# A change to a kernel

A Trainium2 kernel in raw Bass. Each change is traced through the code before it is run; then its result is given, and at the end why.

## The inputs

From the reference program:

~~~python
D_MODEL = 1024
BATCH = 1
SEQ = 256
DEPTH = 2
CHUNK = 64
N_MIXERS = 2
N_A_LAYERS = (DEPTH + 1) // 2
N_B_LAYERS = DEPTH // 2
EPS = 1e-6
RET_HEADS = 4
RET_QK_DIM = D_MODEL // RET_HEADS
RET_V_DIM = 2 * RET_QK_DIM
RET_V_WIDTH = RET_HEADS * RET_V_DIM
RET_IN_WIDTH = 2 * D_MODEL + 2 * RET_V_WIDTH
ROPE_BASE = 10000.0
SGU_BLOCK = 128
SGU_GROUPS = 8
SGU_FFN = 6 * D_MODEL
SGU_HALF = SGU_FFN // 2
SGU_GROUP_DIM = SGU_HALF // SGU_GROUPS
PEER_HEADS = 8
PEER_NKEYS = 128
PEER_EXPERTS = PEER_NKEYS * PEER_NKEYS
PEER_KEY_DIM = 256
PEER_HALF = PEER_KEY_DIM // 2
PEER_TOPK = 16
PEER_TOKEN_BLOCK = 128
DEPTH_2 = 1
MEM_LEN = 256
ATT_WIDTH = D_MODEL // 2
HEAD_DIM = 64
N_ATT_HEADS = ATT_WIDTH // HEAD_DIM
CONV_WIDTH = D_MODEL - ATT_WIDTH
CONV_K = 3
DILATED_PATTERNS = ((128, 1), (512, 4), (2048, 16))
N_MEM_HEADS = 4
MEM_HEAD_DIM = D_MODEL // N_MEM_HEADS
D_FF = 4 * D_MODEL
NORM_EPS = 1e-6
NEG_INF = -1e30
IN_COLS = 3 * ATT_WIDTH + 3 * CONV_WIDTH
def setup_inputs(seed=0):
    out = dict(first_inputs(seed))
    for name, value in second_inputs(seed + 1).items():
        if name != "x":
            out[name + "_2"] = value
    return out
def setup_inputs(seed=0):
    import zlib
    import numpy as np
    out = dict(_drawn_inputs(seed))
    spreads = {}
    factors = {'sgu_b_in': 4.619,
     'sgu_ln_g': 4.043,
     'sgu_ln_b': 7.774,
     'g_mix_2': 3.757,
     'g_attn_out_2': 8.0,
     'g_conv_out_2': 8.0,
     'g_xattn_2': 8.0,
     'g_mem_2': 8.0,
     'g_mlp_2': 4.993,
     'g_final_2': 2.736}
    for name, (base, spread) in spreads.items():
        noise = np.random.default_rng([zlib.crc32(name.encode()), seed]).standard_normal(out[name].shape)
        drawn = base * np.exp(spread * noise) if base else spread * noise
        out[name] = __import__('jax').numpy.asarray(drawn.astype(out[name].dtype))
    for name, factor in factors.items():
        out[name] = (out[name] * factor).astype(out[name].dtype)
    return out
~~~

## The kernel

This version passes the check below. Parts that the changes do not touch are left out, as marked.

~~~python
from contextlib import ExitStack
import numpy as np
import concourse.bass as bass
from concourse import mybir
F32 = mybir.dt.float32
F32R = mybir.dt.float32r
BF16 = mybir.dt.bfloat16
I32 = mybir.dt.int32
U32 = mybir.dt.uint32
ALU = mybir.AluOpType
ACT = mybir.ActivationFunctionType
AX_X = mybir.AxisListType.X
P = 128
D = 1024
S = 256
TT = S // P
KD = D // P
# ... lines 18 to 20 left out
RET_QK = D // RET_HEADS
# ... lines 22 to 25 left out
PEER_HEADS = 8
TOPK = 16
NKEYS = 128
EXPERTS = NKEYS * NKEYS
PICKS = PEER_HEADS * TOPK
UNITS = TT * PEER_HEADS
HEADS = 8
HD = 64
MEM_HEADS = 4
NEG = -1e30
LOWEST = -3.0e38
R = 4
# ... lines 38 to 48 stand in the diff
PI_SAFE = 3.1415925
# ... lines 50 to 61 left out
    return out
# ... lines 63 to 68 stand in the diff
    out = [("ada", l, c) for l in range(2) for c in range(12)]
    out += [("ret_in", c) for c in range(12)] + [("ret_y", h) for h in range(RET_HEADS)] + [("ret_out", c) for c in range(2)]
    out += [("query", 0, c) for c in range(4)] + [("peer", 0, t) for t in range(TT)]
# ... lines 72 to 79 left out
def small_in_order():
    def turned(n):
# ... lines 82 to 92 stand in the diff
    out += turned(5) + [("attT", 0)]
# ... lines 94 to 100 left out
def two_blocks(nc, w, out):
    MATS = matrices(w)
    blocks, first_block_of = [], {}
# ... lines 104 to 109 left out
    SMALL = small_in_order()
    ends_sum, mat_ends = {}, {}
    for (name, _, kt, ns) in MATS:
        for n in ns:
            label = name + (n - 6 if name == ("sgu_v",) else n,)
            last = first_block_of[name + (n,)] + kt // BK - 1
# ... lines 116 to 121 stand in the diff
        def sem(name):
            return ctx.enter_context(nc.semaphore(name))
        mod_base = (nc.sbuf_base + 31) // 32 * 32
        mod = sb("mod", [P, 2, 3, D])
        ring_base = (nc.sbuf_base + 31) // 32 * 32
        ring = sb("ring", [P, R, BK, BN])
        arena_base = (nc.sbuf_base + 31) // 32 * 32
# ... lines 129 to 134 stand in the diff
        gain = sb("gain", [P, 2, D])
        ident = sb("ident", [P, P])
# ... lines 137 to 146 left out
        def at(name, offset, *shape, dt=F32):
            assert offset + int(np.prod(shape)) <= ARENA, name
            return nc.alloc_sbuf_tensor_at(name, [P, *shape], dt, offset=arena_base + 4 * offset)[:]
        hT_high, hT_low = at("hT_high", 0, KD, S, dt=F32R), at("hT_low", 2048, KD, S, dt=F32R)
        hT = (hT_high, hT_low)
        m_row, m_gain = at("m_row", 0, 2, 6, D), at("m_gain", 16384, 4, D)
        c_high, c_low, c_full = at("c_high", 12288, KD, P, dt=F32R), at("c_low", 13312, KD, P, dt=F32R), at("c_full", 14336, KD, P)
        r_qT, r_kT = at("r_qT", 4096, KD, S), at("r_kT", 6144, KD, S)
# ... lines 155 to 167 stand in the diff
        p_ij, p_ijf, p_eq = at("p_ij", 23168, 2, TOPK, dt=U32), at("p_ijf", 23200, 2, TOPK), at("p_eq", 23232, 2, 256)
# ... lines 169 to 177 stand in the diff
        s_bs, s_wsT = at("s_bs", 19456, GROUPS, P), at("s_wsT", 20480, GROUPS, P)
        s_ws, s_wsum = at("s_ws", 21504, GROUPS, P), at("s_wsum", 21504, GROUPS, P)
        m_h = nc.alloc_sbuf_tensor_at("m_h", [P, TT, D], F32, offset=mod_base)[:]
# ... lines 181 to 196 left out
        pair = [ctx.enter_context(nc.psum_tensor(f"pair{i}", [P, 2, 512], F32)) for i in range(3)]
        small = [ctx.enter_context(nc.psum_tensor(f"small{i}", [P, 512], F32)) for i in range(2)]
        w_in = [sem(f"w_in{i}") for i in range(R)]
        w_high, w_low = sem("w_high"), sem("w_low")
# ... lines 201 to 204 left out
        small_ready = sem("small_ready")
# ... lines 206 to 209 left out
        gain_used = sem("gain_used")
        c_ready, ones_ready = sem("c_ready"), sem("ones_ready")
        x_ready, root_ready, h_ready = sem("x_ready"), sem("root_ready"), sem("h_ready")
        rows_ready, spilled, mod_used = sem("rows_ready"), sem("spilled"), sem("mod_used")
        kv_ready, kv_taken, mem_gain_in = sem("kv_ready"), sem("kv_taken"), sem("mem_gain_in")
        mod_in = [sem("mod_in0"), sem("mod_in1")]
        m_gain_in = sem("m_gain_in")
        rope_ang, rope_raw, rope_ready = sem("rope_ang"), sem("rope_raw"), sem("rope_ready")
        scores_ready = sem("scores_ready")
# ... lines 219 to 228 stand in the diff
        mem_in, hyb_in = sem("mem_in"), sem("hyb_in")
        sq_ready, cms_ready, croot_ready, mcv_ready = sem("sq_ready"), sem("cms_ready"), sem("croot_ready"), sem("mcv_ready")
        smax_ready, e_ready, p_ready = sem("smax_ready"), sem("e_ready"), sem("p_ready")
        arow_ready = sem("arow_ready")
        relu_ready, a_ready, a_low = sem("relu_ready"), sem("a_ready"), sem("a_low")
        out_ready, out_done = sem("out_ready"), sem("out_done")
        dve_step, act_step, pool_step = sem("dve_step"), sem("act_step"), sem("pool_step")
        conv_in_ready = sem("conv_in_ready")
        def own(eng, step):
            count, pending = [0], {}
            def did(ins, signal=step, value=None):
                if signal is step:
                    count[0] += 1
                    value = count[0]
                ins.then_inc(signal, 1)
                pending[signal.name] = (signal, value)
            def settle():
                for signal, value in pending.values():
                    eng.wait_ge(signal, value)
                pending.clear()
            return did, settle
        def wait_block_free(eng, old):
            if old in ends_sum:
                which, value = ends_sum[old]
                eng.wait_ge(kv_ready if which == "kv" else sum_ready, value)
            else:
                eng.wait_ge(w_used, old + 1 - sum(e <= old for e in ends_sum))
        def block_after(mat, n):
            return min(mat_ends[mat + (n,)][0] + 2, limit - 1)
        def taken_sum(name):
            i = SUM[name]
            return sum_taken[i % 3], i // 3 + 1
        def taken_small(name):
            i = SMALL[name]
            return small_taken[i % 2], i // 2 + 1
        def sum_of(name):
            return pair[SUM[name] % 3]
# ... lines 266 to 271 stand in the diff
        def _(sp):
            with nc.allow_non_contiguous_dma(reason="one vector of 1024"):
                sp.dma_start(col[:, 0:KD], w["c"][0].rearrange("(k p) -> p k", p=P)).then_inc(c_in, 16)
            for i in range(limit):
                if i >= R:
                    wait_block_free(sp, i - R)
                sp.dma_start(ring[:, i % R], blocks[i]).then_inc(w_in[i % R], 16)
# ... lines 279 to 281 left out
                if i == 3:
                    sp.dma_start(ident[:], w["ident"]).then_inc(cst_in, 16)
# ... lines 284 to 288 left out
        def _(pool):
            def load_gain(n, row):
# ... lines 291 to 319 stand in the diff
                pool.wait_ge(conv_in_ready, 1)
# ... lines 321 to 323 left out
                for tap in (1, 2):
# ... lines 325 to 328 left out
                    did(G.tensor_tensor(b_cv, b_cv, b_sq, ALU.add))
                    settle()
                pool.wait_ge(*taken_sum(("w_in", 3)))
# ... lines 332 to 339 stand in the diff
                pool.dma_start(mod[:, n % 2], bc(spill[n // 2:n // 2 + 1, 3 * (n % 2):3 * (n % 2) + 3, :], [P, 3, D]))\
# ... lines 341 to 349 left out
            load_mod(2)
# ... lines 351 to 357 stand in the diff
                    convolution()
                load_gain(n, row.rearrange("(a d) -> a d", a=1))
        @block.tensor
        def _(pe):
# ... lines 362 to 365 left out
            def open_small(name):
                i = SMALL[name]
                if i >= 2:
# ... lines 369 to 375 stand in the diff
                open_sum(name)
                acc = sum_of(name)
                order = k_order(mat, kt)
                for step, kb in enumerate(order):
# ... lines 380 to 382 left out
                    for t in range(TT):
                        for k in range(BK):
                            kk = kb * BK + k
                            a_high, a_low = tile_of(lhs[0], kk, t), tile_of(lhs[1], kk, t)
                            for j, (a, b) in enumerate(((a_high, high), (a_high, low), (a_low, high))):
                                mm = nc.tensor.matmul(acc[:, t, :], a, b[:, k, :],
# ... lines 389 to 391 left out
            def columns_product(name, mat, n, rhs, kt=KD, before=None):
                open_sum(name)
                acc = sum_of(name)
                for kb in range(kt // BK):
                    if before:
                        before(kb)
                    i = first_block_of[mat + (n,)] + kb
                    high, low = split(i)
                    for nt in range(4):
                        for k in range(BK):
                            kk = kb * BK + k
                            n_tile = slice(nt * P, (nt + 1) * P)
                            for j, (a, b) in enumerate(((high, rhs[0]), (high, rhs[1]), (low, rhs[0]))):
                                mm = nc.tensor.matmul(acc[:, nt // 2, nt % 2 * S:(nt % 2 + 1) * S], a[:, k, n_tile], b[:, kk, :],
                                                      start=(kk == 0 and nt % 2 == 0 and j == 0), stop=(kk == kt - 1 and j == 2),
                                                      skip_group_check=True)
                    mm.then_inc(sum_ready if kb == kt // BK - 1 else w_used, 1)
# ... lines 409 to 427 left out
            def retention():
# ... lines 429 to 456 left out
                def turn_head(h):
                    pe.wait_ge(yg_ready, h + 1)
                    for b in (2 * h, 2 * h + 1):
                        name = ("ygT", b)
                        open_small(name)
                        for q in range(4):
                            t, f = q % 2, 2 * b + q // 2
                            mm = nc.tensor.transpose(small_of(name)[:, q * P:(q + 1) * P], r_g[:, t, f * P:(f + 1) * P], ident[:])
                        mm.then_inc(small_ready, 1)
                def next_head(kb):
                    if kb + 1 < RET_HEADS:
                        turn_head(kb + 1)
                    for b in (2 * kb, 2 * kb + 1):
                        pe.wait_ge(*taken_small(("ygT", b)))
                turn_head(0)
                rows_product(("ret_out", 0), ("ret_out",), 0, r_ygT, 16, next_head)
# ... lines 473 to 508 stand in the diff
                    if h == 0:
# ... lines 510 to 525 stand in the diff
                    wait_hT(6)
# ... lines 527 to 530 left out
                acc = pair[kv_pair]
# ... lines 532 to 662 left out
                def scores(h):
                    name = ("matt", h)
                    open_sum(name)
                    acc = sum_of(name)
                    for t in range(TT):
                        for e in range(2):
                            mm = nc.tensor.matmul(acc[:, t, 0:S], n_qT[:, 2 * h + e, t * P:(t + 1) * P],
                                                  m_kT[:, 2 * h + e, :], start=(e == 0), stop=(e == 1))
                    mm.then_inc(sum_ready, 1)
# ... lines 672 to 716 left out
            for l in range(2):
                for c in range(12):
# ... lines 719 to 723 left out
                    for kb in range(2):
                        i = first_block_of[("ada", l, c)] + kb
                        high, low = split(i)
                        for k in range(BK):
                            kk = kb * BK + k
                            for j, (a, b) in enumerate(((c_high, high), (c_high, low), (c_low, high))):
                                mm = nc.tensor.matmul(sum_of(name)[:, 0, :], a[:, kk, :], b[:, k, :],
# ... lines 731 to 740 left out
# ... lines 741 to 753 stand in the diff
            def low_of(dst, high, full, name=None, signal=(dve_step, None)):
# ... lines 755 to 869 left out
            def retention():
# ... lines 871 to 908 left out
                for c in range(2):
# ... lines 910 to 1021 stand in the diff
# ... lines 1022 to 1263 left out
        def _(act):
            did, settle = own(act, act_step)
            A = nc.scalar
            split_blocks = [0]
# ... lines 1268 to 1277 stand in the diff
                raised[0] += 1
                did(A.activation(dst, full, ACT.Copy), t_high, raised[0])
# ... lines 1280 to 1293 left out
            def take_small(name, dst, src):
                act.wait_ge(small_ready, SMALL[name] + 1)
                did(A.activation(dst, src, ACT.Copy), *taken_small(name))
            def take_sum(name, dst, func=ACT.Copy):
                act.wait_ge(sum_ready, SUM[name] + 1)
                did(A.activation(dst, sum_of(name)[:, :, :], func), *taken_sum(name))
# ... lines 1300 to 1305 stand in the diff
                        act.wait_ge(rope_ang, 1)
                        did(A.activation(r_sin, r_ang, ACT.Sin), rope_raw, 1)
# ... lines 1308 to 1333 left out
# ... lines 1334 to 1385 stand in the diff
                act.dma_start(s_vbias, bc(w["sgu_b_in"][0:1, HALF:2 * HALF], [P, HALF])).then_inc(sgu_in, 16)
                act.dma_start(s_bs.rearrange("p g i -> p (g i)"), bc(w["sgu_b_s"].rearrange("a g i -> a (g i)"), [P, GROUPS * P])).then_inc(sgu_in, 16)
# ... lines 1388 to 1419 left out
                for b in range(CU // 2):
                    act.wait_ge(us_ready, b + 1)
# ... lines 1422 to 1427 stand in the diff
                norm_root(4, x)
# ... lines 1429 to 1431 left out
                act.dma_start(b_ga, bc(w["g_attn_out_2"].rearrange("(a d) -> a d", a=1), [P, 512])).then_inc(hyb_in, 16)
# ... lines 1433 to 1437 left out
                def exponentials(h):
                    act.wait_ge(smax_ready, h + 1)
                    for t, (a, b) in enumerate(((0, P), (P, 384))):
                        sm = b_sm[:, h % 2, a:b]
                        did(A.activation(sm, sm, ACT.Exp, bias=hp[h % 2][:, 2 + t:3 + t], scale=HD ** -0.5), e_ready, 2 * h + t + 1)
# ... lines 1443 to 1474 left out
                def exponentials(h):
                    act.wait_ge(smax_ready, HEADS + h + 1)
                    if h >= 2:
                        act.wait_ge(*taken_small(("mattT", h - 2)))
                    for t in range(TT):
                        did(A.activation(n_p[:, h % 2, t, :], sum_of(("matt", h))[:, t, 0:S], ACT.Exp, bias=hp[h % 2][:, 2 + t:3 + t],
                                         scale=256 ** -0.5, accum_out=hp[h % 2][:, 4 + t:5 + t]), e_ready, 2 * (HEADS + h) + t + 1)
# ... lines 1482 to 1538 left out
def shape_constants():
# ... lines 1540 to 1553 left out
    half = RET_QK // 2
# ... lines 1555 to 1562 left out
def kernel(**inputs):
    import concourse.bacc as bacc
    from concourse.bass_utils import run_bass_kernel_spmd
# ... lines 1566 to 1571 stand in the diff
    out = nc.dram_tensor("out", (1, S, D), F32, kind="ExternalOutput").ap()
    two_blocks(nc, w, out)
    return run_bass_kernel_spmd(nc, [arrays], core_ids=[0]).results[0]["out"]
~~~

## The check

Each version is built for the chip and then run in the instruction-level simulator with its race detector on. The run must end, and the outputs must be finite and agree with the reference within bounds. A version can fail by a data race, a semaphore race, a deadlock, NaN or inf, wrong values, a read of memory that it has not written, or a refusal by the build. The simulator fills memory that was never written with NaN and refuses most reads of bytes that still belong to an earlier tile. The race detector takes semaphore waits and drains, with what follows from them, as order. Queue order serves between TensorE's matmuls and transposes, except in the row-tile case below; on another engine it does not order a compute instruction's write after an earlier compute instruction's read, whatever the distance. It also counts as data races, when nothing orders them, two engines on one PSUM bank and 32-partition quadrant, reads included; two matmuls from different row tiles of one tiling mode into one bank and quadrant; and two Pool instructions in which different Q7 cores both read or both write the same 16 partitions, the cores being counted from each operand's start partition. A wait on an engine's compute instruction covers its earlier compute instructions. Most reads of SBUF or PSUM bytes last written under another tensor's name are refused, padding included.

## Change 1, to the kernel above

~~~diff
--- before.py
+++ after.py
@@ -38,11 +38,12 @@
 RH = 4
 BN = 512
 BK = 4
-U_SLOTS = 4
-V_SLOTS = 8
-V_LAG = 3
+ROW_SLOTS = 10
+DOTS = 16
+DIAGS = 4
+STEPS = 16
+LEAD = 7
 CONV_AT = 4
-GROUP = 4
 TWO_PI_1 = 6.28125
 TWO_PI_2 = 0.0019350051879882812
 TWO_PI_3 = float(2 * np.pi - 6.28125 - 0.0019350051879882812)
@@ -63,6 +64,17 @@
 def k_order(mat, kt):
     order = list(range(kt // BK))
     return order[::-1] if mat == ("w_out",) else order
+def pick_slots():
+    at = [[s % ROW_SLOTS for s in range(TT * PICKS)],
+          [s % 8 for s in range(TT * PICKS // 2 + 32)] + [s % ROW_SLOTS for s in range(TT * PICKS // 2 - 32)]]
+    before, held = [], {}
+    for l in range(2):
+        row = []
+        for s, slot in enumerate(at[l]):
+            row.append(held.get(slot))
+            held[slot] = l * TT * PICKS + s
+        before.append(row)
+    return at, before
 def numbered(names):
     return {name: i for i, name in enumerate(names)}
 def sums_in_order():
@@ -82,11 +94,11 @@
         return [("hT", n, t, g) for t in range(TT) for g in range(2)]
     out = turned(0) + [("ret_s", h) for h in range(RET_HEADS)] + [("ygT", b) for b in range(8)]
     for l in range(2):
-        out += [("keysT", l, b) for b in range(4)] + turned(1 + 2 * l)
-        out += [("scores", l, 0)]
+        out += turned(1 + 2 * l)
+        out += [("scores", l, c, t) for c in range(3) for t in range(TT)]
         if l == 1:
             out += turned(6)
-        out += [("scores", l, i) for i in range(1, UNITS)]
+        out += [("scores", l, 3, t) for t in range(TT)]
         if l == 0:
             out += turned(2) + [("wsT", b) for b in range(2)] + [("ws_sum", b) for b in range(2)]
             out += [("mixed", b) for b in range(CU // 2)]
@@ -116,6 +128,10 @@
             ends_sum[last] = ("kv", n + 1) if name == ("mem_kv",) else ("sum", SUM[label] + 1)
             mat_ends[name + (n,)] = [first_block_of[name + (n,)] + kt // BK - 1]
     limit = len(blocks)
+    kv_first = first_block_of[("mem_kv", 0)]
+    high_at = [i % 2 if kv_first <= i < kv_first + 8 else i % RH for i in range(limit)]
+    high_before = [max((j for j in range(i) if high_at[j] == high_at[i]), default=None) for i in range(limit)]
+    SLOT, SLOT_BEFORE = pick_slots()
     with ExitStack() as ctx:
         def sb(name, shape, dt=F32):
             return ctx.enter_context(nc.sbuf_tensor(name, shape, dt))
@@ -129,6 +145,7 @@
         ARENA = 24832
         arena = sb("arena", [P, ARENA])
         ring_low = nc.alloc_sbuf_tensor_at("ring_low", [P, R, BK, BN], F32R, offset=ring_base)
+        high_base = (nc.sbuf_base + 31) // 32 * 32
         ring_high = sb("ring_high", [P, RH, BK, BN], F32R)
         x = sb("x", [P, TT, D])
         gain_base = (nc.sbuf_base + 31) // 32 * 32
@@ -155,13 +172,16 @@
         r_ygT = (at("r_yg_high", 4096, 16, S, dt=F32R), at("r_yg_low", 8192, 16, S, dt=F32R))
         r_v, r_h, r_g = at("r_v", 8192, TT, 2048), at("r_h", 4096, TT, D), at("r_g", 12288, TT, 2048)
         r_sT, r_decay = at("r_sT", 16384, RET_HEADS, 384), at("r_decay", 17920, RET_HEADS, 384)
-        r_cos, r_sin, r_tmp = at("r_cos", 19456, S), at("r_sin", 19712, S), at("r_tmp", 19968, 2, 512)
-        r_turn, r_int = at("r_turn", 19968, S), at("r_int", 20224, S, dt=I32)
-        r_pos, r_ang = at("r_pos", 22016, S, dt=I32), at("r_ang", 22272, S)
-        p_qT, p_keysT, p_keys = at("p_qT", 4096, 16, S), at("p_keysT", 8192, 16, P), at("p_keys", 14336, 16, P)
-        u_buf, v_buf = at("u_buf", 10240, U_SLOTS, D), at("v_buf", 14336, V_SLOTS, D)
+        r_cos, r_sin, r_tmp = at("r_cos", 19456, S), at("r_sin", 19712, S), at("r_tmp", 22528, 2, 512)
+        r_turn, r_int = at("r_turn", 23552, S), at("r_int", 23808, S, dt=I32)
+        r_pos, r_ang = at("r_pos", 24064, S, dt=I32), at("r_ang", 24320, S)
+        p_s, p_qT, p_keysT = at("p_s", 4096, TT, 2048), at("p_qT", 18432, 2, 4, S), at("p_keysT", 20480, 16, P)
+        arena_rows = [at(f"uv{i}", 8192 + 2048 * i, 2, D) for i in range(6)]
+        low_rows = [at(f"uv_low{i}", 2048 * i, 2, D) for i in range(2)]
+        high_rows = [nc.alloc_sbuf_tensor_at(f"uv_high{i}", [P, 2, D], F32, offset=high_base + 8192 * (2 + i))[:] for i in range(2)]
+        uv_rows = [arena_rows + low_rows + high_rows, arena_rows + high_rows + low_rows]
         p_h = nc.alloc_sbuf_tensor_at("p_h", [P, TT, D], F32, offset=gain_base)[:]
-        p_tmp = at("p_tmp", 0, D)
+        p_tmp = at("p_tmp", 4096, D)
         p_row, p_top, p_pos = at("p_row", 22528, 2, NKEYS), at("p_top", 22784, 2, TOPK), at("p_pos", 22816, 2, TOPK, dt=U32)
         p_posf = at("p_posf", 22848, 2, TOPK)
         p_cand, p_best, p_at = at("p_cand", 22880, TOPK, TOPK), at("p_best", 23136, TOPK), at("p_at", 23152, TOPK, dt=U32)
@@ -169,9 +189,8 @@
         p_i, p_ef, p_d, p_e = (at("p_i", 23744, 2, TOPK), at("p_ef", 23776, TOPK), at("p_d", 23792, TOPK),
                                at("p_e", 23808, TOPK))
         p_idx, p_gate = at("p_idx", 23824, PICKS, dt=I32), at("p_gate", 23952, PICKS)
-        p_z, p_dot, p_act, p_w = (at("p_z", 24080, 8), at("p_dot", 24088, 2, GROUP), at("p_act", 24096, 2, GROUP),
-                                  at("p_w", 24104, 2, GROUP))
-        p_iota, p_diag = at("p_iota", 24112, TOPK), at("p_diag", 24128, 4, P)
+        p_z, p_dot, p_act, p_w = at("p_z", 24080, 8), at("p_dot", 24088, DOTS), at("p_act", 24104, DOTS), at("p_w", 24120, DOTS)
+        p_iota, p_diag = at("p_iota", 24136, TOPK), at("p_diag", 24160, DIAGS, P)
         s_u, s_v, s_h = at("s_u", 4096, CU, S), at("s_v", 10240, TT, HALF), at("s_h", 10240, TT, D)
         s_us = (at("s_us_high", 4096, CU, S, dt=F32R), at("s_us_low", 10240, TT, CU, P, dt=F32R))
         s_vbias, s_t = at("s_vbias", 16384, HALF), at("s_t", 16384, 12, S)
@@ -219,10 +238,9 @@
         y_sq, y_ms, y_root, yg_ready = sem("y_sq"), sem("y_ms"), sem("y_root"), sem("yg_ready")
         keys_in, iota_in = sem("keys_in"), sem("iota_in")
         best_ready, exp_ready, idx_ready = sem("best_ready"), sem("exp_ready"), sem("idx_ready")
-        u_in = [sem(f"u_in{i}") for i in range(U_SLOTS)]
-        v_in = [sem(f"v_in{i}") for i in range(V_SLOTS)]
-        u_used, v_used = sem("u_used"), sem("v_used")
-        act_ready, weight_ready, diag_ready = sem("act_ready"), sem("weight_ready"), sem("diag_ready")
+        uv_in = [sem(f"uv_in{i}") for i in range(ROW_SLOTS)]
+        dot_ready, diag_ready, uv_used = sem("dot_ready"), sem("diag_ready"), sem("uv_used")
+        choice_step = sem("choice_step")
         sgu_in, ws_zero = sem("sgu_in"), sem("ws_zero")
         v_raw, v_gelu, v_ms, v_root, v_ready = (sem(n) for n in ("v_raw", "v_gelu", "v_ms", "v_root", "v_ready"))
         us_ready, us_done = sem("us_ready"), sem("us_done")
@@ -266,6 +284,12 @@
         def small_of(name):
             return small[SMALL[name] % 2]
         kv_pair = (SUM[("peer", 1, 1)] + 1) % 3
+        landed = {}
+        loads = [0] * ROW_SLOTS
+        for l in range(2):
+            for s in range(TT * PICKS):
+                loads[SLOT[l][s]] += 1
+                landed[l, s] = (uv_in[SLOT[l][s]], 16 * loads[SLOT[l][s]])
         block = ctx.enter_context(nc.Block())
         bc = lambda ap, shape: ap.broadcast_to(shape)
         @block.sync
@@ -291,29 +315,20 @@
                 if n >= 2:
                     pool.wait_ge(gain_used, n - 1)
                 pool.dma_start(gain[:, n % 2, :], bc(row, [P, D])).then_inc(gain_in[n % 2], 16)
-            def gather_u(l, t, k):
-                s = (l * TT + t) * PICKS + k
-                if k % TOPK == 0:
-                    pool.wait_ge(idx_ready, s // TOPK + 1)
-                if s >= U_SLOTS:
-                    pool.wait_ge(u_used, s - U_SLOTS + 1)
-                nc.gpsimd.indirect_dma_start(u_buf[:, s % U_SLOTS, :], None, experts_u,
-                                             bass.IndirectOffsetOnAxis(ap=p_idx[:, k:k + 1], axis=0))\
-                    .then_inc(u_in[s % U_SLOTS], 16)
-            def gather_v(l, t, k):
-                s = (l * TT + t) * PICKS + k
-                if s >= V_SLOTS:
-                    pool.wait_ge(v_used, s - V_SLOTS + 1)
-                nc.gpsimd.indirect_dma_start(v_buf[:, s % V_SLOTS, :], None, experts_v,
-                                             bass.IndirectOffsetOnAxis(ap=p_idx[:, k:k + 1], axis=0))\
-                    .then_inc(v_in[s % V_SLOTS], 16)
             def gathers(l):
-                picks = [(l, t, k) for t in range(TT) for k in range(PICKS)]
-                for n in range(len(picks) + V_LAG):
-                    if n < len(picks):
-                        gather_u(*picks[n])
-                    if n >= V_LAG:
-                        gather_v(*picks[n - V_LAG])
+                for s in range(TT * PICKS):
+                    if s % TOPK == 0:
+                        pool.wait_ge(idx_ready, l * UNITS + s // TOPK + 1)
+                    if s == 5:
+                        pool.wait_ge(small_ready, SMALL[("scores", l, 3, TT - 1)] + 1)
+                    if l == 1 and SLOT[l][s] >= 8:
+                        pool.wait_ge(kv_ready, 4)
+                    if SLOT_BEFORE[l][s] is not None:
+                        pool.wait_ge(uv_used, SLOT_BEFORE[l][s] + 1)
+                    k = s % PICKS
+                    nc.gpsimd.indirect_dma_start(uv_rows[l][SLOT[l][s]].rearrange("p a d -> p (a d)"), None, experts,
+                                                 bass.IndirectOffsetOnAxis(ap=p_idx[:, k:k + 1], axis=0))\
+                        .then_inc(landed[l, s][0], 16)
             def convolution():
                 G = nc.gpsimd
                 did, settle = own(pool, pool_step)
@@ -332,8 +347,7 @@
                 did(G.tensor_tensor(b_cv, b_cv, b_bgT, ALU.mult))
                 settle()
                 did(G.tensor_tensor(b_sq, b_cv, b_cv, ALU.mult), sq_ready, 1)
-            experts_u = w["peer_u"].rearrange("l e d -> (l e) d")
-            experts_v = w["peer_v"].rearrange("l e d -> (l e) d")
+            experts = w["peer_uv"].rearrange("l e a d -> (l e) (a d)")
             def load_mod(n):
                 if n >= 2:
                     pool.wait_ge(mod_used, n - 1)
@@ -351,7 +365,7 @@
             gathers(0)
             load_mod(3)
             gathers(1)
-            pool.wait_ge(u_used, 2 * TT * PICKS)
+            pool.wait_ge(dot_ready, 2 * TT * PICKS)
             rows = (w["norm_final"], w["g_mix_2"], w["g_xattn_2"], w["g_mlp_2"], w["g_final_2"])
             for n, row in enumerate(rows):
                 if n == 4:
@@ -369,7 +383,7 @@
                     pe.wait_ge(small_taken[i % 2], i // 2)
             def split(i):
                 pe.wait_ge(w_low, i + 1)
-                return ring_high[:, i % RH], ring_low[:, i % R]
+                return ring_high[:, high_at[i]], ring_low[:, i % R]
             def tile_of(lhs, k, t):
                 return lhs[:, t, k, :] if len(lhs.shape) == 4 else lhs[:, k, t * P:(t + 1) * P]
             def rows_product(name, mat, n, lhs, kt, before=None):
@@ -473,36 +487,29 @@
                 rows_product(("ret_out", 1), ("ret_out",), 1, r_ygT, 16)
             def peer(l):
                 n = 1 + 2 * l
-                pe.wait_ge(keys_in, 16 * (l + 1))
-                for b in range(4):
-                    name = ("keysT", l, b)
-                    open_small(name)
-                    for q in range(4):
-                        mm = nc.tensor.transpose(small_of(name)[:, q * P:(q + 1) * P], p_keys[:, 4 * b + q, :], ident[:])
-                    mm.then_inc(small_ready, 1)
                 turn_rows(n, p_h)
-                for b in range(4):
-                    pe.wait_ge(*taken_small(("keysT", l, b)))
-                def scores(i):
-                    t, h = divmod(i, PEER_HEADS)
-                    name = ("scores", l, i)
-                    pe.wait_ge(*taken_sum(("query", l, h // 2)))
-                    open_small(name)
-                    for p in range(2):
-                        mm = nc.tensor.matmul(small_of(name)[:, p * P:(p + 1) * P], p_qT[:, 2 * h + p, t * P:(t + 1) * P],
-                                              p_keysT[:, 2 * h + p, :], start=True, stop=True)
-                    mm.then_inc(small_ready, 1)
+                def scores(c):
+                    pe.wait_ge(keys_in, 16 * (l + 1))
+                    pe.wait_ge(*taken_sum(("query", l, c)))
+                    for t in range(TT):
+                        name = ("scores", l, c, t)
+                        open_small(name)
+                        for q in range(4):
+                            mm = nc.tensor.matmul(small_of(name)[:, q * P:(q + 1) * P], p_qT[:, c % 2, q, t * P:(t + 1) * P],
+                                                  p_keysT[:, 4 * c + q, :], start=True, stop=True)
+                        mm.then_inc(small_ready, 1)
                 columns_product(("query", l, 0), ("query", l), 0, hT, before=parts_of_hT(n))
                 scores(0)
-                for c in range(1, 4):
-                    columns_product(("query", l, c), ("query", l), c, hT)
+                columns_product(("query", l, 1), ("query", l), 1, hT)
+                columns_product(("query", l, 2), ("query", l), 2, hT)
+                scores(1)
+                columns_product(("query", l, 3), ("query", l), 3, hT)
+                scores(2)
                 if l == 1:
                     turn_rows(6, m_h)
-                scores(1)
+                scores(3)
                 for i in range(UNITS):
                     t, h = divmod(i, PEER_HEADS)
-                    if i + 2 < UNITS:
-                        scores(i + 2)
                     if l == 1 and i < 8:
                         memory_block(i // 2, i % 2)
                     name = ("peer", l, t)
@@ -510,16 +517,16 @@
                         open_sum(name)
                     acc = sum_of(name)
                     for k in range(h * TOPK, (h + 1) * TOPK):
-                        s = (l * TT + t) * PICKS + k
-                        pe.wait_ge(diag_ready, s + 1)
-                        pe.wait_ge(v_in[s % V_SLOTS], 16 * (s // V_SLOTS + 1))
+                        s = t * PICKS + k
+                        n = l * TT * PICKS + s
+                        pe.wait_ge(diag_ready, n + 1)
+                        v = uv_rows[l][SLOT[l][s]][:, 1, :]
                         for half in range(2):
-                            mm = nc.tensor.matmul(acc[:, half, :], p_diag[:, s % 4, :],
-                                                  v_buf[:, s % V_SLOTS, half * 512:(half + 1) * 512],
+                            mm = nc.tensor.matmul(acc[:, half, :], p_diag[:, n % DIAGS, :], v[:, half * 512:(half + 1) * 512],
                                                   start=(k == 0), stop=(k == PICKS - 1))
-                        mm.then_inc(v_used, 1)
+                        mm.then_inc(uv_used, 1)
                     if h == PEER_HEADS - 1:
-                        pe.wait_ge(v_used, (l * TT + t + 1) * PICKS)
+                        pe.wait_ge(uv_used, (l * TT + t + 1) * PICKS)
                         pe.sem_inc(sum_ready, 1)
             def memory_block(c, kb):
                 if c == 0 and kb == 0:
@@ -741,13 +748,14 @@
         @block.vector
         def _(dve):
             did, settle = own(dve, dve_step)
+            chose, chose_before = own(dve, choice_step)
             V = nc.vector
             split_blocks = [0]
             def lows(upto):
                 while split_blocks[0] <= upto:
                     i = split_blocks[0]
                     dve.wait_ge(w_high, i + 1)
-                    did(V.tensor_tensor(ring_low[:, i % R], ring[:, i % R], ring_high[:, i % RH].bitcast(F32), ALU.subtract),
+                    did(V.tensor_tensor(ring_low[:, i % R], ring[:, i % R], ring_high[:, high_at[i]].bitcast(F32), ALU.subtract),
                         w_low, i + 1)
                     split_blocks[0] += 1
             lowered = [0]
@@ -910,112 +918,103 @@
                     lows(block_after(("ret_out",), c))
                     add_product(("ret_out", c), c, r_tmp[:, :, :], mod[:, 0, 2, :])
                 sublayer_done()
-            def first_level(l, t, h):
-                name = ("scores", l, t * PEER_HEADS + h)
-                dve.wait_ge(small_ready, SMALL[name] + 1)
-                for p in range(2):
-                    srow, rest = small_of(name)[:, p * P:(p + 1) * P], p_row[:, p, :]
-                    top, pos = p_top[:, p, :], p_pos[:, p, :]
-                    did(V.max(top[:, 0:8], srow))
-                    settle()
-                    did(V.max_index(pos[:, 0:8], top[:, 0:8], srow))
-                    settle()
-                    did(V.match_replace(rest, top[:, 0:8], srow, LOWEST), *(taken_small(name) if p else (dve_step, None)))
-                    settle()
-                    did(V.max(top[:, 8:16], rest))
-                    settle()
-                    did(V.max_index(pos[:, 8:16], top[:, 8:16], rest))
-                settle()
-            def second_level(l, t, h):
+            def choose(l, i, step):
+                t, h = divmod(i, PEER_HEADS)
+                unit = l * UNITS + i
                 sq = [P, TOPK, TOPK]
-                did(V.tensor_copy(p_posf, p_pos))
-                did(V.tensor_tensor(p_cand, bc(p_top[:, 0, :].unsqueeze(2), sq), bc(p_top[:, 1, :].unsqueeze(1), sq), ALU.add))
-                settle()
                 cand = p_cand.rearrange("p a b -> p (a b)")
-                did(V.max(p_best[:, 0:8], cand))
-                settle()
-                did(V.max_index(p_at[:, 0:8], p_best[:, 0:8], cand))
-                settle()
-                did(V.match_replace(cand, p_best[:, 0:8], cand, LOWEST))
-                settle()
-                did(V.max(p_best[:, 8:16], cand))
-                settle()
-                did(V.max_index(p_at[:, 8:16], p_best[:, 8:16], cand))
-                settle()
-                did(V.tensor_scalar(p_d, p_best, p_best[:, 0:1], None, ALU.subtract), best_ready, (l * TT + t) * 8 + h + 1)
-            def choose(l, t, h):
-                sq = [P, TOPK, TOPK]
-                did(V.tensor_scalar(p_ij[:, 0, :], p_at, 4, None, ALU.logical_shift_right))
-                did(V.tensor_scalar(p_ij[:, 1, :], p_at, 15, None, ALU.bitwise_and))
-                settle()
-                did(V.tensor_copy(p_ijf, p_ij))
-                settle()
-                for p in range(2):
-                    eq = p_eq[:, p, :].rearrange("p (a b) -> p a b", b=TOPK)
-                    did(V.tensor_tensor(eq, bc(p_ijf[:, p, :].unsqueeze(2), sq), bc(p_iota.unsqueeze(1), sq), ALU.is_equal))
-                settle()
-                for p in range(2):
-                    eq = p_eq[:, p, :].rearrange("p (a b) -> p a b", b=TOPK)
-                    did(V.tensor_tensor(eq, eq, bc(p_posf[:, p, :].unsqueeze(1), sq), ALU.mult))
-                settle()
-                did(V.tensor_reduce(p_i.rearrange("p a b -> p (a b)"), p_eq.rearrange("p a (b c) -> p (a b) c", c=TOPK), AX_X, ALU.add))
-                settle()
-                did(V.tensor_scalar(p_ef, p_i[:, 0, :], float(NKEYS), float(l * EXPERTS), ALU.mult, ALU.add))
-                settle()
-                did(V.tensor_tensor(p_idx[:, h * TOPK:(h + 1) * TOPK], p_ef, p_i[:, 1, :], ALU.add),
-                    idx_ready, (l * TT + t) * 8 + h + 1)
-            def gates(l, t, h):
-                unit = (l * TT + t) * 8 + h
-                dve.wait_ge(exp_ready, unit + 1)
-                did(V.tensor_reduce(p_z[:, 0:1], p_e, AX_X, ALU.add))
-                settle()
-                did(V.reciprocal(p_z[:, 1:2], p_z[:, 0:1]))
-                settle()
-                did(V.tensor_scalar(p_gate[:, h * TOPK:(h + 1) * TOPK], p_e, p_z[:, 1:2], None, ALU.mult))
-                settle()
-            def group(l, t, q):
-                for k in range(q * GROUP, (q + 1) * GROUP):
-                    s = (l * TT + t) * PICKS + k
-                    dve.wait_ge(u_in[s % U_SLOTS], 16 * (s // U_SLOTS + 1))
-                    ub = u_buf[:, s % U_SLOTS, :]
-                    did(V.tensor_tensor_reduce(out=ub, in0=ub, in1=p_h[:, t, :], scale=1.0, scalar=0.0, op0=ALU.mult,
-                                               op1=ALU.add, accum_out=p_dot[:, q % 2, k % GROUP:k % GROUP + 1]), u_used, s + 1)
-                n = (l * TT + t) * (PICKS // GROUP) + q
-                dve.wait_ge(act_ready, n + 1)
-                did(V.tensor_tensor(p_w[:, q % 2, :], p_act[:, q % 2, :], p_gate[:, q * GROUP:(q + 1) * GROUP], ALU.mult),
-                    weight_ready, n + 1)
+                rows = [p_s[:, t, h * 256 + p * P:h * 256 + (p + 1) * P] for p in range(2)]
+                eqs = [p_eq[:, p, :].rearrange("p (a b) -> p a b", b=TOPK) for p in range(2)]
+                chose_before()
+                if step == 0:
+                    dve.wait_ge(*taken_small(("scores", l, h // 2, t)))
+                    for p in range(2):
+                        chose(V.max(p_top[:, p, 0:8], rows[p]))
+                elif step == 1:
+                    for p in range(2):
+                        chose(V.max_index(p_pos[:, p, 0:8], p_top[:, p, 0:8], rows[p]))
+                elif step == 2:
+                    for p in range(2):
+                        chose(V.match_replace(p_row[:, p, :], p_top[:, p, 0:8], rows[p], LOWEST))
+                elif step == 3:
+                    for p in range(2):
+                        chose(V.max(p_top[:, p, 8:16], p_row[:, p, :]))
+                elif step == 4:
+                    for p in range(2):
+                        chose(V.max_index(p_pos[:, p, 8:16], p_top[:, p, 8:16], p_row[:, p, :]))
+                elif step == 5:
+                    chose(V.tensor_copy(p_posf, p_pos))
+                    chose(V.tensor_tensor(p_cand, bc(p_top[:, 0, :].unsqueeze(2), sq), bc(p_top[:, 1, :].unsqueeze(1), sq), ALU.add))
+                elif step == 6:
+                    chose(V.max(p_best[:, 0:8], cand))
+                elif step == 7:
+                    chose(V.max_index(p_at[:, 0:8], p_best[:, 0:8], cand))
+                elif step == 8:
+                    chose(V.match_replace(cand, p_best[:, 0:8], cand, LOWEST))
+                elif step == 9:
+                    chose(V.max(p_best[:, 8:16], cand))
+                elif step == 10:
+                    chose(V.tensor_scalar(p_d, p_best, p_best[:, 0:1], None, ALU.subtract), best_ready, unit + 1)
+                    chose(V.max_index(p_at[:, 8:16], p_best[:, 8:16], cand))
+                elif step == 11:
+                    chose(V.tensor_scalar(p_ij[:, 0, :], p_at, 4, None, ALU.logical_shift_right))
+                    chose(V.tensor_scalar(p_ij[:, 1, :], p_at, 15, None, ALU.bitwise_and))
+                elif step == 12:
+                    chose(V.tensor_copy(p_ijf, p_ij))
+                elif step == 13:
+                    for p in range(2):
+                        chose(V.tensor_tensor(eqs[p], bc(p_ijf[:, p, :].unsqueeze(2), sq), bc(p_iota.unsqueeze(1), sq), ALU.is_equal))
+                    dve.wait_ge(exp_ready, unit + 1)
+                    chose(V.tensor_reduce(p_z[:, 0:1], p_e, AX_X, ALU.add))
+                elif step == 14:
+                    for p in range(2):
+                        chose(V.tensor_tensor(eqs[p], eqs[p], bc(p_posf[:, p, :].unsqueeze(1), sq), ALU.mult))
+                    chose(V.reciprocal(p_z[:, 1:2], p_z[:, 0:1]))
+                elif step == 15:
+                    chose(V.tensor_reduce(p_i.rearrange("p a b -> p (a b)"), p_eq.rearrange("p a (b c) -> p (a b) c", c=TOPK), AX_X, ALU.add))
+                    chose(V.tensor_scalar(p_gate[:, h * TOPK:(h + 1) * TOPK], p_e, p_z[:, 1:2], None, ALU.mult))
+                    chose_before()
+                    chose(V.tensor_scalar(p_ef, p_i[:, 0, :], float(NKEYS), float(l * EXPERTS), ALU.mult, ALU.add))
+                    chose_before()
+                    chose(V.tensor_tensor(p_idx[:, h * TOPK:(h + 1) * TOPK], p_ef, p_i[:, 1, :], ALU.add), idx_ready, unit + 1)
+            def dot(l, s):
+                dve.wait_ge(*landed[l, s])
+                n = l * TT * PICKS + s
+                u = uv_rows[l][SLOT[l][s]][:, 0, :]
+                V.tensor_tensor_reduce(out=u, in0=u, in1=p_h[:, s // PICKS, :], scale=1.0, scalar=0.0, op0=ALU.mult, op1=ALU.add,
+                                       accum_out=p_dot[:, n % DOTS:n % DOTS + 1]).then_inc(dot_ready, 1)
             def peer(l):
                 n = 1 + 2 * l
                 dve.wait_ge(mod_in[1], 16 * (l + 1))
                 norm(n, x, p_h, mod[:, 1, 1, :], mod[:, 1, 0, :])
                 lows_hT(n)
                 lows(block_after(("query", l), 0))
-                dve.wait_ge(iota_in, 16 * (l + 1))
-                units = [divmod(i, PEER_HEADS) for i in range(UNITS)]
-                first_level(l, 0, 0)
-                second_level(l, 0, 0)
-                choose(l, 0, 0)
-                lows(block_after(("query", l), 1))
-                gates(l, 0, 0)
-                for c in range(2, 4):
+                dve.wait_ge(iota_in, 16)
+                for step in range(STEPS):
+                    choose(l, 0, step)
+                for c in range(1, 3):
                     lows(block_after(("query", l), c))
+                settle()
                 if l == 1:
                     norm(6, m_h, m_h, m_row_gain)
                     lows_hT(6)
+                    lows(kv_first + 1)
+                    settle()
                 for i in range(UNITS):
-                    t, h = units[i]
-                    nxt = units[i + 1] if i + 1 < UNITS else None
-                    if l == 1 and i < 8:
-                        lows(min(first_block_of[("mem_kv", 0)] + i + 2, limit - 1))
-                    for g in range(4):
-                        group(l, t, h * 4 + g)
-                        if g == 0 and nxt:
-                            first_level(l, *nxt)
-                            second_level(l, *nxt)
-                        if g == 1 and nxt:
-                            choose(l, *nxt)
-                        if g == 3 and nxt:
-                            gates(l, *nxt)
+                    for k in range(TOPK):
+                        dot(l, i * TOPK + k)
+                        late = LEAD + 2
+                        if i == 0 and k < STEPS // 2:
+                            choose(l, 1, 2 * k)
+                            choose(l, 1, 2 * k + 1)
+                        if 0 < i < UNITS - 1 and k < late:
+                            choose(l, i + 1, k + LEAD)
+                        if i + 2 < UNITS and k >= late:
+                            choose(l, i + 2, k - late)
+                        if k == late and l == 1 and i < 8:
+                            lows(min(kv_first + i + 2, limit - 1))
+                        if k == late and l == 0 and i == 1:
+                            lows(block_after(("query", l), 3))
                     if i == PEER_HEADS:
                         add_experts(l, 0)
                 add_experts(l, 1)
@@ -1268,10 +1267,10 @@
             def highs(upto):
                 while split_blocks[0] <= upto:
                     i = split_blocks[0]
-                    if i >= RH:
-                        wait_block_free(act, i - RH)
+                    if high_before[i] is not None:
+                        wait_block_free(act, high_before[i])
                     act.wait_ge(w_in[i % R], 16 * (i // R + 1))
-                    did(A.activation(ring_high[:, i % RH], ring[:, i % R], ACT.Copy), w_high, i + 1)
+                    did(A.activation(ring_high[:, high_at[i]], ring[:, i % R], ACT.Copy), w_high, i + 1)
                     split_blocks[0] += 1
             raised = [0]
             def high_of(dst, full):
@@ -1300,6 +1299,7 @@
             def columns(t):
                 return t.rearrange("p (a b) t -> p a (b t)", b=2)
             def retention():
+                load_keys(0)
                 for c in range(4):
                     highs(block_after(("ret_in",), c))
                     if c == 0:
@@ -1334,52 +1334,68 @@
                 yg_high(RET_HEADS - 1)
                 for c in range(2):
                     highs(block_after(("ret_out",), c))
+            def load_keys(l):
+                act.dma_start(p_keysT, w["keys_turned"][l]).then_inc(keys_in, 16)
             def peer(l):
                 n = 1 + 2 * l
                 act.wait_ge(x_ready, NORM[n] + 1)
-                act.dma_start(p_keys, w["peer_sub_keys"][l].rearrange("h p k d -> k (h p) d")).then_inc(keys_in, 16)
+                if l == 0:
+                    act.dma_start(p_iota, bc(w["iota"], [P, TOPK])).then_inc(iota_in, 16)
                 if l == 1:
                     act.dma_start(m_row_gain, bc(w["g_mem_2"].rearrange("(a d) -> a d", a=1), [P, D])).then_inc(mem_gain_in, 16)
                     act.dma_start(m_h, w["mem_2"][0].rearrange("(t p) d -> p t d", p=P)).then_inc(mem_in, 16)
-                act.dma_start(p_iota, bc(w["iota"], [P, TOPK])).then_inc(iota_in, 16)
                 norm_root(n, x)
-                for b in range(4):
-                    take_small(("keysT", l, b), p_keysT[:, 4 * b:4 * b + 4, :].rearrange("p a k -> p (a k)"), small_of(("keysT", l, b))[:, :])
                 take_hT(n)
                 def exponentials(i):
                     act.wait_ge(best_ready, l * UNITS + i + 1)
                     did(A.activation(p_e, p_d, ACT.Exp), exp_ready, l * UNITS + i + 1)
-                for c in range(4):
-                    highs(block_after(("query", l), c))
-                    take_sum(("query", l, c), columns(p_qT[:, 4 * c:4 * c + 4, :]))
-                    if c == 0:
-                        highs(block_after(("query", l), 1))
-                        exponentials(0)
+                def take_query(c):
+                    take_sum(("query", l, c), columns(p_qT[:, c % 2]))
+                def take_scores(c):
+                    for t in range(TT):
+                        name = ("scores", l, c, t)
+                        take_small(name, p_s[:, t, c * 512:(c + 1) * 512], small_of(name)[:, :])
+                highs(block_after(("query", l), 0))
+                take_query(0)
+                take_scores(0)
+                highs(block_after(("query", l), 1))
+                take_query(1)
+                exponentials(0)
+                highs(block_after(("query", l), 2))
+                take_query(2)
+                take_scores(1)
+                take_query(3)
+                take_scores(2)
                 if l == 1:
                     norm_root(6, m_h)
                     take_hT(6)
+                    highs(kv_first + 1)
+                take_scores(3)
                 for i in range(UNITS):
                     if l == 1 and i < 8:
-                        highs(min(first_block_of[("mem_kv", 0)] + i + 2, limit - 1))
+                        highs(min(kv_first + i + 2, limit - 1))
                     if l == 1 and i in (2, 4, 6, 8):
                         c = i // 2 - 1
                         act.wait_ge(kv_ready, c + 1)
                         dst = columns(m_kT[:, 4 * c:4 * c + 4, :]) if c < 2 else m_v[:, :, (c - 2) * 512:(c - 1) * 512]
                         did(A.activation(dst, pair[kv_pair][:, :, :], ACT.Copy), kv_taken, c + 1)
-                    for g in range(4):
-                        n = (l * UNITS + i) * 4 + g
-                        q = n % 2
-                        act.wait_ge(u_used, GROUP * (n + 1))
-                        did(A.activation(p_act[:, q, :], p_dot[:, q, :], ACT.Gelu_apprx_tanh), act_ready, n + 1)
-                        act.wait_ge(weight_ready, n + 1)
-                        for k in range(GROUP):
-                            s = n * GROUP + k
-                            if s >= 4:
-                                act.wait_ge(v_used, s - 3)
-                            did(A.activation(p_diag[:, s % 4, :], ident[:], ACT.Copy, scale=p_w[:, q, k:k + 1]),
-                                diag_ready, s + 1)
-                        if g == 2 and i + 1 < UNITS:
+                    for k in range(TOPK):
+                        s = i * TOPK + k
+                        n = l * TT * PICKS + s
+                        act.wait_ge(dot_ready, n + 1)
+                        d = n % DOTS
+                        did(A.activation(p_act[:, d:d + 1], p_dot[:, d:d + 1], ACT.Gelu_apprx_tanh))
+                        settle()
+                        did(A.activation(p_w[:, d:d + 1], p_act[:, d:d + 1], ACT.Copy, scale=p_gate[:, s % PICKS:s % PICKS + 1]))
+                        settle()
+                        if n >= DIAGS:
+                            act.wait_ge(uv_used, n - DIAGS + 1)
+                        did(A.activation(p_diag[:, n % DIAGS, :], ident[:], ACT.Copy, scale=p_w[:, d:d + 1]), diag_ready, n + 1)
+                        if k == (6 if i == 0 else 4) and i + 1 < UNITS:
                             exponentials(i + 1)
+                    if l == 0 and i == 1:
+                        highs(block_after(("query", l), 3))
+                act.wait_ge(uv_used, TT * PICKS * (l + 1))
             def sgu():
                 act.wait_ge(x_ready, NORM[2] + 1)
                 act.dma_start(s_ws, w["sgu_w_s"][0].rearrange("g i j -> i g j")).then_inc(sgu_in, 16)
@@ -1422,6 +1438,7 @@
                     high_of(s_us[0][:, 2 * b:2 * b + 2, :], s_t[:, 4 + 2 * (b % 2):6 + 2 * (b % 2), :])
                     if b >= 2 and b % 2 == 0:
                         highs(first_block_of[("sgu_out", 0)] + b // 2 + 1)
+                load_keys(1)
                 for c in range(2):
                     highs(block_after(("sgu_out",), c))
             def hybrid():
@@ -1566,6 +1583,9 @@
     nc = bacc.Bacc("TRN2", target_bir_lowering=False, num_devices=1)
     arrays = {name: np.ascontiguousarray(inputs[name]) for name in INPUTS}
     arrays.update(shape_constants())
+    arrays["peer_uv"] = np.stack([arrays.pop("peer_u"), arrays.pop("peer_v")], axis=2)
+    keys = arrays.pop("peer_sub_keys").transpose(0, 4, 1, 2, 3)
+    arrays["keys_turned"] = np.ascontiguousarray(keys.reshape(2, P, 16, P))
     arrays = {f"in_{name}": a for name, a in arrays.items()}
     w = {name[3:]: nc.dram_tensor(name, a.shape, mybir.dt.from_np(a.dtype), kind="ExternalInput").ap()
          for name, a in arrays.items()}
~~~

### Trace

1. The diff in order.
 - Constants: ROW_SLOTS=10, DOTS=16, DIAGS=4, STEPS=16, LEAD=7 replace the U/V slots and GROUP.
 - `pick_slots` gives slot and previous-holder tables for 256 picks per layer.
 - `small_in_order` drops keysT and packs scores as (c, t).
 - `high_at`/`high_before` give ring_high slots, with the 8 mem_kv blocks on 0 and 1.
 - Arena: `r_tmp`, `r_turn`, `r_int`, `r_pos`, `r_ang` move; `p_s`, `p_qT`, `p_keysT`, `uv_rows`, `p_tmp`, `p_dot`..`p_diag` are placed anew.
 - Semaphores: `uv_in[10]`, `dot_ready`, `uv_used`, `choice_step`.
 - Pool: one gather per pick. PE: new scores order. DVE: 16-step `choose` between dots, plus `lows`. ACT: new peer body, `load_keys`, `highs` at new places. Host: `peer_uv` and `keys_turned`.

2. Arena spans in words. `p_s` is 4096..8192, the six arena rows 8192..20480, `p_qT` 18432..20480, `p_keysT` 20480..22528, and `r_tmp` 22528..23552. `p_diag` is 24160..24672, inside 24832. Row 5 shares bytes with `p_qT`. Can gather 5 land under the scores matmuls? `if s == 5: pool.wait_ge(small_ready, SMALL[("scores", l, 3, TT - 1)] + 1)` waits for the last scores product, after query 3. In layer 0 that also frees hT (the low rows, 0..4096) and ring_high slots 2 and 3. Closed.

3. Slots. In layer 0 s=0..9 have no holder, and s=10 waits `uv_used` 1. In layer 1 s=0..159 use s%8, s=160 takes slot 0 (holder s=152), and s=168 takes slot 8 and waits `kv_ready` 4, when hT of the memory has been read. `landed` counts loads per slot, and each reload follows the use of the previous one, so no `uv_in` wait can be met by a different load. The last, s=255, is slot (255-160)%10=5. Closed.

4. `p_dot` column n%16: may dot n overwrite a value ACT still reads? Dot n waits for gather n, and Pool had by then waited for `uv_used` of a pick at least 8 back; that matmul needed its diag, which followed the gelu. Pick n-16 is older. PE reads v with only a `diag_ready` wait, but diag follows `dot_ready`, which follows `landed`. Closed by the chain.

5. ACT same-engine hazards. The gelu, `settle()`, the `p_w` write, `settle()`, and the diag follow one another, and the next `settle()` includes the pending `diag_ready`. The Trainium skill's VectorE page says that pipeline drain alone does not make same-engine read-after-write safe; here waits stand between. On DVE `chose_before()` opens every step, and step 15 has two more inside. Closed.

6. Query phase of layer 0, block numbers. Ada is 24 products of 2 blocks (0..47), ret_in 12 of 2 (48..71), ret_out 2 of 4 (72..79), so query takes 80..87. `block_after` adds 2 to the last block: 83, 85, 87, 89 for c=0..3. PE runs query 0, scores 0, query 1, query 2, scores 1, query 3, scores 2, scores 3. ACT calls highs to 83, 85 and 87 and takes in matching order. DVE calls lows to 83, runs all of `choose(l, 0, ...)`, then lows to 85 and 87. `exponentials(0)` on ACT needs step 10 of unit 0, which needs only `take_scores(0)`. This phase completes.

7. `p_qT[:, c % 2]`: query 2 overwrites what scores 0 read. `take_query(2)` waits for sum query 2, issued on PE after scores 0. Query 3 against scores 1 is the same. Closed.

8. Unit loop, first trip. DVE at i=0, k=6 runs dot 6, then steps 12 and 13 of unit 1; step 13 waits `exp_ready` 2. ACT calls `exponentials(1)` after k=6, needing dots through 6 and `best_ready` 2, from step 10 at k=5. It moves. Middle trips: step 13 of unit i+1 is at k=6, the exponential at k=4, and step 10 at k=3. It moves.

9. i=1 in layer 0 with the extra blocks. DVE, inside the k loop: `if k == late and l == 0 and i == 1: lows(block_after(("query", l), 3))`, with late = LEAD+2 = 9. `split_blocks` on DVE stands at 88, so `lows(89)` first does `dve.wait_ge(w_high, 89)`, before dot s=26. Who raises `w_high` to 89? ACT's `highs(89)`. It was last called with 87, so `w_high` stands at 88.

10. Where ACT calls it: `if l == 0 and i == 1:` / `highs(block_after(("query", l), 3))` is at the indentation of `for k in range(TOPK):`, so it comes after all 16 trips of k. Trip k=10 of i=1 is s=26, which begins `act.wait_ge(dot_ready, n + 1)`, that is `dot_ready` ≥ 27. DVE has issued dots 0..25, so `dot_ready` stops at 26. DVE waits for ACT's block 88, and ACT waits for DVE's dot 26.

11. Can anything else break this? Only ACT `highs` signals `w_high`. Could an earlier call have reached 88? The printed calls in peer(0) stop at `block_after(("query", l), 2)` = 87, and retention's at ret_out's 81. Does DVE skip the blocks as done? Its earlier calls also stop at 87. Is the `limit - 1` clamp reached? Sgu blocks follow, so no. The placement of `lows` at k=9 leaves dots 26..31 behind it. The cycle is certain on every schedule.

12. Contrast with layer 1: ACT's `highs(min(kv_first + i + 2, ...))` stands before the k loop and DVE's `lows` at k=9 follows, so that one moves. Only the layer 0 pair is inverted.

13. Other places. Blocks 88 and 89 take ring_high slots 0 and 1, clear of the gathered rows; 90 and 91 wait for `uv_used`. `load_keys(1)` over `s_wsT`/`s_wsum` follows `us_ready` 12. `p_tmp` at 4096 is written at i=8, when the t=0 rows of `p_s` have been read. `p_iota` is loaded once at 24136, and no printed sgu tensor covers it. None gives an earlier fault.

14. Forecast: the orderings of memory and semaphores hold in what is printed. In layer 0, unit 1, VectorE should stop on `w_high` 89 while ScalarE stops on `dot_ready` 27, and PE, Pool and SP then starve behind them. A deadlock is expected.

Verdict before the run: it deadlocks (chance of passing: 4 in 100).

### Result

The version deadlocked.

~~~text
DeadlockException: Deadlock detected!
simulate(): machine quiescent with 53 timeline(s) still parked — deadlock:
  core 0 I-11789: parked on SemWait { wait: SyncWait { sync_type: semaphore, id: 104, ant_name: Some("w_high"), wait_mode: sem_ge_imm, wait_value: Some(89), wait_reg: None }, receive_overhead_ns: 7 }
  core 0 I-15898: parked on SemWait { wait: SyncWait { sync_type: semaphore, id: 161, ant_name: Some("dot_ready"), wait_mode: sem_ge_imm, wait_value: Some(27), wait_reg: None }, receive_overhead_ns: 8 }
  core 0 I-340: parked on SemWait { wait: SyncWait { sync_type: semaphore, id: 107, ant_name: Some("w_used"), wait_mode: sem_ge_imm, wait_value: Some(47), wait_reg: None }, receive_overhead_ns: 0 }
[cut]
~~~

## Trying a fix

Step 10 found it: I-11789 waits `w_high` 89, I-15898 `dot_ready` 27; the raise must precede ScalarE's `k` loop. Against step 12, layer 1 likely repeats the slip: at i=2, two-slot `highs` needs `memory_block(1, 0)`, which likely awaits `kv_taken` 1, signalled afterwards.

~~~diff
--- before.py
+++ after.py
@@ -1373,6 +1373,4 @@
                 take_scores(3)
                 for i in range(UNITS):
-                    if l == 1 and i < 8:
-                        highs(min(kv_first + i + 2, limit - 1))
                     if l == 1 and i in (2, 4, 6, 8):
                         c = i // 2 - 1
@@ -1380,4 +1378,8 @@
                         dst = columns(m_kT[:, 4 * c:4 * c + 4, :]) if c < 2 else m_v[:, :, (c - 2) * 512:(c - 1) * 512]
                         did(A.activation(dst, pair[kv_pair][:, :, :], ACT.Copy), kv_taken, c + 1)
+                    if l == 1 and i < 8:
+                        highs(min(kv_first + i + 2, limit - 1))
+                    if l == 0 and i == 1:
+                        highs(block_after(("query", l), 3))
                     for k in range(TOPK):
                         s = i * TOPK + k
@@ -1394,6 +1396,4 @@
                         if k == (6 if i == 0 else 4) and i + 1 < UNITS:
                             exponentials(i + 1)
-                    if l == 0 and i == 1:
-                        highs(block_after(("query", l), 3))
                 act.wait_ge(uv_used, TT * PICKS * (l + 1))
             def sgu():
~~~

Blocks 88 and 89 need only query 2's blocks 84 and 85 free, which holds before unit 1, so ScalarE raises `w_high` without any dot of that unit. In layer 1 `kv_ready` 1 comes from TensorE's unit 1, before the block that `highs` then awaits. No new memory or slot is used. The risk lies in left-out lines, later sublayers among them, that the first deadlock kept from running; a pass is likely. Chance of passing: 80 in 100.

The patched version passed the check.

The run confirms the patched version as a whole; it was not run on a chip. The patch cures the cycle, but "must precede ScalarE's `k` loop" is too strong: trips k = 0..9 need only dots that VectorE issues before its `lows`, so the raise could follow any of them. The layer 1 swap guesses at a left-out wait, and no run tested it alone.

## Why change 1 failed

The rule comes from the code: each engine's stream waits in order, so two engines block for good when each stands before the signal that the other needs. Before the change, both engines split query 3's blocks, and two beyond, ahead of the unit loop, where no dot waited. The Trainium skill's page on hangs lists unsatisfiable semaphore waits as a cause, so a chip would hang too (not run).

The trace in hindsight. Steps 9 and 10 decided it, with both values exact.

Step 12 is likely false where it says of layer 1 "so that one moves". The failing version never got that far, TensorE's wait for `kv_taken` is left out, and the patched version has the order reversed, so no run shows that fault by itself. The old kernel's `highs` there waited for a block four back, `kv_first`, whose use by TensorE comes before the first `kv_taken` and cannot need it; the two-slot table made it two back.

Step 4's "at least 8 back" is false: at the layer boundary, s = 0 of layer 1 follows s = 250 of layer 0 in its slot, which is 6 back. The conclusion stands, 16 being farther.

Step 13 rested partly on left-out lines. The first result settles only the layer 0 cycle; the pass covers the patched version as a whole.

To carry over. When work is interleaved into per-pick loops on two engines, find for each shared semaphore the exact trip at which one engine waits and the place where the other signals, and check that nothing the other waits for before that signal comes only after the first engine's wait. Include every wait reached through a reused slot or accumulator, such as the kv pair here.
